# A change to a kernel

A Trainium2 kernel in raw Bass. Each change is traced through the code before it is run; then its result is given, and at the end why.

## The inputs

From the reference program:

~~~python
D_MODEL = 2048
BATCH = 1
SEQ = 256
DEPTH = 2
RET_HEADS = 4
RET_HEAD_DIM = D_MODEL // 8
RET_V_DIM = D_MODEL // 8
RET_W = RET_HEADS * RET_HEAD_DIM
RET_VW = RET_HEADS * RET_V_DIM
RET_CHUNK = 128
ROPE_BASE = 10000.0
LRU_W = D_MODEL // 2
LRU_BLOCKS = 8
LRU_BW = LRU_W // LRU_BLOCKS
LRU_CONV = 4
LRU_C = 8.0
MOBA_HEADS = 16
MOBA_HEAD_DIM = D_MODEL // MOBA_HEADS
MOBA_W = MOBA_HEADS * MOBA_HEAD_DIM
MOBA_BLOCK = 256
MOBA_TOPK = 3
MOBA_QCHUNK = 32
REL_BUCKETS = 32
REL_MAX_DIST = 128
D_FF = 11 * D_MODEL // 4
FFN_CONV = 3
EPS = 1e-6
EV_IN = 3 * RET_W + RET_VW + 2 * LRU_W
EV_CAT = RET_VW + LRU_W
OD_IN = 3 * MOBA_W
kernel_name = "hybrid_retention_rglru_moba_convffn"
_drawn_inputs = setup_inputs
def setup_inputs(seed: int = 0) -> dict:
    key = jax.random.key(seed)
    ks = jax.random.split(key, 24)
    ne = (DEPTH + 1) // 2
    no = DEPTH // 2
    f32 = jnp.float32
    def nrm(k, shape, fan):
        return jax.random.normal(k, shape, f32) * (fan ** -0.5)
    def gain(k, shape):
        return 1.0 + 0.02 * jax.random.normal(k, shape, f32)
    def small(k, shape):
        return 0.01 * jax.random.normal(k, shape, f32)
    u = jax.random.uniform(ks[11], (ne, LRU_W), f32, minval=0.9, maxval=0.999)
    p = u ** (1.0 / LRU_C)
    lam = jnp.log(p) - jnp.log1p(-p)
    return {
        "x": jax.random.normal(ks[0], (BATCH, SEQ, D_MODEL), f32),
        "norm_mix": gain(ks[1], (DEPTH, D_MODEL)),
        "norm_ffn": gain(ks[2], (DEPTH, D_MODEL)),
        "ev_w_in": nrm(ks[3], (ne, D_MODEL, EV_IN), D_MODEL),
        "ret_norm": gain(ks[4], (ne, RET_VW)),
        "lru_conv_w": nrm(ks[5], (ne, LRU_CONV, LRU_W), LRU_CONV),
        "lru_conv_b": small(ks[6], (ne, LRU_W)),
        "lru_w_a": nrm(ks[7], (ne, LRU_BLOCKS, LRU_BW, LRU_BW), LRU_BW),
        "lru_b_a": small(ks[8], (ne, LRU_W)),
        "lru_w_i": nrm(ks[9], (ne, LRU_BLOCKS, LRU_BW, LRU_BW), LRU_BW),
        "lru_b_i": small(ks[10], (ne, LRU_W)),
        "lru_lambda": lam,
        "ev_w_out": nrm(ks[12], (ne, EV_CAT, D_MODEL), EV_CAT),
        "od_w_in": nrm(ks[13], (no, D_MODEL, OD_IN), D_MODEL),
        "q_norm": gain(ks[14], (no, MOBA_HEAD_DIM)),
        "k_norm": gain(ks[15], (no, MOBA_HEAD_DIM)),
        "od_w_out": nrm(ks[16], (no, MOBA_W, D_MODEL), MOBA_W),
        "rel_bias": 0.1 * jax.random.normal(ks[17], (REL_BUCKETS, MOBA_HEADS), f32),
        "ffn_w_up": nrm(ks[18], (DEPTH, D_MODEL, 2 * D_FF), D_MODEL),
        "ffn_conv_w": nrm(ks[19], (DEPTH, FFN_CONV, 2 * D_FF), FFN_CONV),
        "ffn_conv_b": small(ks[20], (DEPTH, 2 * D_FF)),
        "ffn_w_down": nrm(ks[21], (DEPTH, D_FF, D_MODEL), D_FF),
    }
def setup_inputs(seed=0):
    import zlib
    import numpy as np
    out = dict(_drawn_inputs(seed))
    spreads = {}
    factors = {'norm_ffn': 2.71,
     'ret_norm': 6.013,
     'lru_conv_b': 2.689,
     'lru_b_a': 64.0,
     'lru_b_i': 54.247,
     'q_norm': 8.0,
     'k_norm': 8.0,
     'rel_bias': 26.333,
     'ffn_conv_b': 5.542}
    for name, (base, spread) in spreads.items():
        noise = np.random.default_rng([zlib.crc32(name.encode()), seed]).standard_normal(out[name].shape)
        drawn = base * np.exp(spread * noise) if base else spread * noise
        out[name] = __import__('jax').numpy.asarray(drawn.astype(out[name].dtype))
    for name, factor in factors.items():
        out[name] = (out[name] * factor).astype(out[name].dtype)
    return out
~~~

## The kernel

This version passes the check below. Parts that the changes do not touch are left out, as marked.

~~~python
import numpy as np
import concourse.bass as bass
from concourse import mybir
F32, F32R = mybir.dt.float32, mybir.dt.float32r
ALU, ACT, AX = mybir.AluOpType, mybir.ActivationFunctionType, mybir.AxisListType
P = 128
D = 2048
S = 256
KT = D // P
D_FF = 11 * D // 4
FT = D_FF // P
NB = 512
BT = NB // P
CT = 2
RING = 4
KC = KT // CT
FC = FT // CT
# ... lines 18 to 34 left out
EVEN_BLOCKS = [("xl", 0, 4096), ("xl", 1, 4608), ("gl", 0, 5120), ("gl", 1, 5632),
               ("q", 0, 0), ("k", 0, 1024), ("v", 0, 2048), ("g", 0, 3072),
               ("q", 1, 512), ("k", 1, 1536), ("v", 1, 2560), ("g", 1, 3584)]
ODD_BLOCKS = [(kind, i, at * D + i * NB) for i in range(4) for at, kind in enumerate("qkv")]
INB = len(EVEN_BLOCKS)
EVEN_GROUPS = [0, 1, 0, 1, 0, 0, 1, 0, 0, 1, 0, 1]
ODD_GROUPS = [0, 1, 0, 1, 1, 0, 1, 1, 0, 1, 1, 0]
RET_SCORE_BANK, RET_OUT_BANK = (4, 2), (6, 0)
ATT_BANK, QK_SUM_BANK = (0, 0, 0, 4), 2
LAYER_BLOCKS = INB + OUTB + 2 * PAIRS + OUTB
# ... lines 45 to 50 stand in the diff
        self.n_in = layer * LAYER_BLOCKS
        self.n_out = self.n_in + INB
        self.n_up = self.n_out + OUTB
        self.n_down = self.n_up + 2 * PAIRS
        self.q_in = layer * LAYER_TURNS
        self.q_out = self.q_in + INB * KC // RING
        self.q_up = self.q_out + OUTB * KC // RING
        self.q_down = self.q_up + 2 * PAIRS * KC // RING
        own_in = 10 if layer == 0 else 8
# ... lines 60 to 65 left out
class Steps:
    def __init__(self, eng, sem):
        self.eng, self.sem, self.base, self.n = eng, sem, 0, 0
    def __call__(self, instruction):
        self.n += 1
        instruction.then_inc(self.sem, 1)
    def sync(self):
        self.eng.wait_ge(self.sem, self.base + self.n)
def spread(ap, n):
    return bass.AP(ap.tensor, ap.offset, [ap.ap[0], [0, n], ap.ap[1]])
def build(nc, x_t, params, w_gates, rope, decay, rel_bias, buckets, identity,
# ... lines 77 to 81 left out
    def place(name, shape, dtype=F32, offset=None):
        size = int(np.prod(shape[1:])) * 4
        if offset is None:
# ... lines 85 to 87 left out
    raw, _ = place("raw", [P, RING, CT, NB])
    w_hi, _ = place("w_hi", [P, RING, CT, NB], F32R)
    w_lo, _ = place("w_lo", [P, RING, CT, NB], F32R)
    x_res, _ = place("x_res", [P, KT, S])
    xs, _ = place("xs", [P, KT, 2, S], F32R)
    act, act_at = place("act", [P, FT, 2, S], F32R)
    cross, _ = place("cross", [P, BT, S])
# ... lines 95 to 101 left out
    ones, _ = place("ones", [P, P])
# ... lines 103 to 108 left out
    def work(name, shape, offset=None):
        if offset is None:
# ... lines 111 to 117 left out
    lru_w, _ = work("lru_w", [P, BT, S])
# ... lines 119 to 131 left out
    aq, _ = work("aq", [P, 2, BT, S])
    ak, _ = work("ak", [P, 2, BT, S])
# ... lines 134 to 136 left out
    att_sq, _ = work("att_sq", [P, BT, S])
    rel_ext, _ = place("rel_ext", [P, HEADS], F32, act_at)
    bucket_t, _ = place("bucket_t", [P, 3 * P], F32, act_at + 64)
    line, _ = place("line", [P, 3 * P], F32, act_at + 64 + 3 * P * 4)
    bias_line = nc.dram_tensor("bias_line", (HEADS, 3 * P), F32, kind="Internal").ap()
    ps = nc.alloc_psum_tensor("ps", [P, 8, NB], F32)
    def sem(name):
        return nc.alloc_semaphore(name)
# ... lines 145 to 150 stand in the diff
    first_hi, first_lo, xs_hi, xs_lo = sem("first_hi"), sem("first_lo"), sem("xs_hi"), sem("xs_lo")
    squared, ss_added, ss_ready = sem("squared"), sem("ss_added"), sem("ss_ready")
    stat_summed, stat_read, stat_rsq, rstd_ready = sem("stat_summed"), sem("stat_read"), sem("stat_rsq"), sem("rstd_ready")
    dve_step, act_step = sem("dve_step"), sem("act_step")
    tap_first, conv_done, gelu_done = sem("tap_first"), sem("conv_done"), sem("gelu_done")
    prod_ready, act_hi, act_lo = sem("prod_ready"), sem("act_hi"), sem("act_lo")
    lam_abs, lam_exp, lru_c_ready = sem("lam_abs"), sem("lam_exp"), sem("lru_c_ready")
    line_done, line_copied, line_stored = sem("line_done"), sem("line_copied"), sem("line_stored")
    bias_loaded = sem("bias_loaded")
    xc_first, xc_ready = sem("xc_first"), sem("xc_ready")
    gelu_gl = sem("gelu_gl")
    gates_done, gates_read, lru_tanh, lru_sqrt = sem("gates_done"), sem("gates_read"), sem("lru_tanh"), sem("lru_sqrt")
    mix_prod, mix_hi, mix_lo = sem("mix_prod"), sem("mix_hi"), sem("mix_lo")
    rot_ready, gate_silu = sem("rot_ready"), sem("gate_silu")
    ret_scored, ret_s_ready, ret_out = sem("ret_scored"), sem("ret_s_ready"), sem("ret_out")
    ret_squared, ret_copied, ret_summed, ret_rsq, ret_stat_read = (
        sem("ret_squared"), sem("ret_copied"), sem("ret_summed"), sem("ret_rsq"), sem("ret_stat_read"))
    qk_squared, qk_summed, qk_rsq, qk_stat_read, qk_ready = (
        sem("qk_squared"), sem("qk_summed"), sem("qk_rsq"), sem("qk_stat_read"), sem("qk_ready"))
    scored, negmax_ready, exp_done, probs_ready = (
        sem("scored"), sem("negmax_ready"), sem("exp_done"), sem("probs_ready"))
    turned, turned_copied, pv_done = sem("turned"), sem("turned_copied"), sem("pv_done")
    stored = sem("stored")
# ... lines 174 to 176 left out
    def tiles(bank, n=4):
        return ps[:, bank:bank + (n + 1) // 2, :].rearrange("p b (u s) -> p (b u) s", s=S)[:, 0:n, :]
    def chunk_end(q, c):
        return RING * q + c + 1
    MIX_ORDER = ([4, 5, 6, 7, 0, 1, 2, 3], list(range(KC)))
# ... lines 182 to 184 left out
    def _(sp):
        def load(w, q, c, cols, rows):
            s = c % RING
            turn = q + c // RING
            if not (isinstance(turn, int) and turn == 0):
                sp.wait_ge(lo_ready, RING * (turn - 1) + s + 1)
            src = w[rows * CT * P:(rows + 1) * CT * P, cols].rearrange("(t p) n -> p t n", p=P)
            sp.dma_start(raw[:, s, :, :], src).then_inc(landed[s], 16)
        for ph in phases:
# ... lines 194 to 199 stand in the diff
                    load(w_out[l], ph.q_out + 2 * b, c, slice(b * NB, (b + 1) * NB), MIX_ORDER[l][c])
            with sp.Fori(0, PAIRS) as j:
                for half in range(2):
                    for c in range(KC):
                        load(w_up[l], ph.q_up + 4 * j + 2 * half, c, bass.ds(j * NB + half * D_FF, NB), c)
            for b in range(OUTB):
                for c in range(FC):
                    load(w_down[l], ph.q_down, FC * b + c, slice(b * NB, (b + 1) * NB), c)
    @block.gpsimd
    def _(pool):
        nc.gpsimd.memset(ones[:, :], 1.0).then_inc(consts_set, 1)
        pool.wait_ge(consts_set, 1)
        nc.gpsimd.memset(rel_ext[REL_BUCKETS:REL_BUCKETS + 1, :], MASKED).then_inc(consts_set, 1)
        pool.dma_start(rel_ext[0:REL_BUCKETS, :], rel_bias).then_inc(bias_tables_loaded, 16)
        pool.dma_start(bucket_t[0:REL_BUCKETS + 1, :], buckets).then_inc(bias_tables_loaded, 16)
        pool.wait_ge(x_loaded[3], 16)
# ... lines 216 to 222 left out
        pool.wait_ge(chunk_used, RING * LAYER_TURNS)
        hankel = bass.AP(bias_line.tensor, 0, [[1, P], [3 * P, HEADS], [1, S]])
        pool.dma_start(bias[:, :, :], hankel).then_inc(bias_loaded, 16)
        for b in range(OUTB):
            pool.wait_ge(acc_drained, phases[1].n_down + b + 1)
            pool.dma_start(out_t[:, b * BT:(b + 1) * BT, :], x_res[:, b * BT:(b + 1) * BT, :]).then_inc(stored, 16)
        pool.wait_ge(stored, 16 * OUTB)
    @block.scalar
    def _(eng):
        act_f = nc.scalar.activation
# ... lines 233 to 250 stand in the diff
            ins.then_inc(xs_hi, 1)
            eng.wait_ge(ss_added, 4 * norm + j)
            act_f(buf_g[:, :, :], x_res[:, j * BT:(j + 1) * BT, :], ACT.Square).then_inc(squared, 1)
        def split_x_pair(c):
            for t in range(CT * c, CT * (c + 1)):
                ins = act_f(xs[:, t, 0, :], x_res[:, t, :], ACT.Copy, scale=param("gain", t))
            ins.then_inc(first_hi, 1)
            if c % 2:
# ... lines 259 to 261 left out
                act_f(buf_g[:, :, :], x_res[:, j * BT:(j + 1) * BT, :], ACT.Square).then_inc(squared, 1)
        def residual(stage, j, n, used, group, norm):
            if stage == 2:
                copy_cross(n, used, group)
            if stage == 3 and norm is not None:
                eng.wait_ge(acc_drained, n + 1)
                split_x(j, norm)
        def stats(norm):
            eng.wait_ge(stat_read, norm + 1)
            act_f(stat_y, stat_v, ACT.Abs_reciprocal_sqrt).then_inc(stat_rsq, 1)
        def mlp_post(stage, ph, half, j):
            n, k = ph.n_up + 2 * j + half, ph.layer * 2 * PAIRS + 2 * j + half
            buf = buf_v if half else buf_g
            if stage == 2:
                copy_cross(n, chunk_end(ph.q_up + 4 * j + 2 * half, KC - 1), half)
            if stage == 3:
                eng.wait_ge(normed, ph.normed_up + 2 * j + half + 1)
                for t in range(BT):
                    w = conv_at(ph.layer, FFN_TAPS - 1, half, j, t)
                    b = conv_b_at(ph.layer, half, j, t)
                    ins = act_f(buf[:, t, :], h[:, t, :], ACT.Identity, scale=w, bias=b)
                ins.then_inc(tap_first, 1)
            if stage == 6 and half == 0:
                eng.wait_ge(conv_done, k + 1)
                act_f(buf_g[:, :, :], buf_g[:, :, :], ACT.Gelu_apprx_tanh).then_inc(gelu_done, 1)
            if stage == 7 and half == 1:
                g = ph.layer * PAIRS + j
                eng.wait_ge(prod_ready, g + 1)
                act_f(act[:, bass.ds(j * BT, BT), 0, :], buf_v[:, :, :], ACT.Copy).then_inc(act_hi, 1)
# ... lines 291 to 303 left out
        def lru_gates(stage, half):
# ... lines 305 to 308 left out
            if stage == 5:
                for t in range(BT):
                    ins = act_f(buf_v[:, t, :], tiles(6)[:, t, :], ACT.Sigmoid, bias=param("lru_b_i", half * BT + t))
                ins.then_inc(gates_read, 1)
            if stage == 6:
                step.sync()
                eng.wait_ge(lru_c_ready, 1)
                for t in range(BT):
                    c = half * BT + t
                    ins = act_f(lru_t[:, t, :], buf_g[:, t, :], ACT.Tanh, scale=lru_c[:, c:c + 1])
                ins.then_inc(lru_tanh, 1)
        def lru_root(half):
            eng.wait_ge(lru_tanh, half + 1)
            act_f(buf_g[:, :, :], lru_t[:, :, :], ACT.Sqrt, scale=-1.0).then_inc(lru_sqrt, 1)
        def mix_split(k, first_tile, src):
# ... lines 324 to 326 left out
            act_f(act[:, first_tile:first_tile + BT, 0, :], src, ACT.Copy).then_inc(mix_hi, 1)
        def gelu_branch(half):
            eng.wait_ge(normed, 3 + half)
            act_f(gl_gelu[:, half * BT:(half + 1) * BT, :], h[:, :, :], ACT.Gelu_apprx_tanh).then_inc(gelu_gl, 1)
        def silu_gate(grp):
            eng.wait_ge(normed, (7, 10)[grp])
            act_f(ret_gate[:, :, :], h[:, :, :], ACT.Silu).then_inc(gate_silu, 1)
        def ret_square(grp):
            eng.wait_ge(ret_out, grp + 1)
            act_f(ret_sq[:, :, :], tiles(RET_OUT_BANK[grp]), ACT.Square).then_inc(ret_squared, 1)
        def ret_rsqrt(grp):
            eng.wait_ge(ret_stat_read, grp + 1)
            act_f(buf_g[:, 0:2, :], buf_g[:, 2:4, :], ACT.Abs_reciprocal_sqrt).then_inc(ret_rsq, 1)
        def qk_square(i, is_k):
            src = ak if is_k else aq
            eng.wait_ge(normed, phases[1].normed_in + 2 * i + is_k + 1)
            act_f(att_sq[:, :, :], src[:, i % 2, :, :], ACT.Square).then_inc(qk_squared, 1)
        def qk_rsqrt(i, is_k):
            eng.wait_ge(qk_stat_read, 2 * i + is_k + 1)
            act_f(buf_g[:, :, :], buf_v[:, :, :], ACT.Abs_reciprocal_sqrt).then_inc(qk_rsq, 1)
        def exps(i, heads):
            eng.wait_ge(negmax_ready, i + 1)
            for b in heads:
                for r, part in enumerate((slice(0, P), slice(P, 3 * P))):
                    k = 2 * b + r
                    ins = act_f(probs[:, b, part], probs[:, b, part], ACT.Exp, bias=small[:, 1, k:k + 1],
                                accum_out=small[:, 2, k:k + 1])
            ins.then_inc(exp_done, 1)
        def copy_turned(i):
            eng.wait_ge(turned, i + 1)
            act_f(probs_t[:, :, :], ps[:, ATT_BANK[i]:ATT_BANK[i] + BT, 0:3 * P], ACT.Copy).then_inc(turned_copied, 1)
        def att_split(i):
            eng.wait_ge(pv_done, i + 1)
            act_f(act[:, i * BT:(i + 1) * BT, 0, :], tiles(ATT_BANK[i]), ACT.Copy).then_inc(mix_hi, 1)
# ... lines 361 to 367 stand in the diff
                lru_gates(stage, (2, 5).index(b))
            if b in (3, 6) and stage == 4:
                lru_root((3, 6).index(b))
            if b in (4, 7) and stage == 6:
                half = (4, 7).index(b)
                mix_split(half, 8 + half * BT, buf_v[:, :, :])
            if b in (3, 4) and stage == 3:
                gelu_branch(b - 3)
            if b in (8, 12) and stage == 3:
                silu_gate((8, 12).index(b))
            if (b, stage) in ((8, 4), (11, 4)):
# ... lines 379 to 391 stand in the diff
            if kind in (1, 2):
                if stage == 3:
                    qk_square(i, kind - 1)
                if stage == 5:
                    qk_rsqrt(i, kind - 1)
            if (b, stage) in ((3, 5), (6, 5), (9, 5), (12, 2)):
                exps(i - 1, (0, 1))
            if (b, stage) in ((3, 6), (6, 6), (9, 6), (12, 3)):
# ... lines 400 to 402 left out
            if (b, stage) in ((4, 7), (7, 7), (10, 7), (12, 5)):
                att_split((4, 7, 10, 12).index(b))
        for ph in phases:
            l = ph.layer
            post = odd_post if l else even_post
            for b in range(INB):
                for c in range(KC):
                    split(ph.q_in + 2 * b, c)
# ... lines 411 to 417 stand in the diff
                        residual(c, 3, phases[0].n_down + 3, RING * ph.q_in, 1, 2)
                    if (l, b, c) == (0, 0, 5):
                        eng.wait_ge(line_done, 1)
                        act_f(line[0:HEADS, :], ps[0:HEADS, 5, 0:3 * P], ACT.Copy).then_inc(line_copied, 1)
                    if (l, b, c) == (0, 1, 4):
                        eng.wait_ge(lam_abs, 1)
                        act_f(small[:, 1, :], small[:, 0, :], ACT.Exp, scale=-1.0).then_inc(lam_exp, 1)
                    post(b, c)
                    if (b, c) == (1, 0):
                        stats(2 * l)
            for b in range(OUTB):
                for c in range(KC):
                    split(ph.q_out + 2 * b, c)
                    if b == 0:
                        post(INB, c)
                    else:
                        residual(c, b - 1, ph.n_out + b - 1, RING * (ph.q_out + 2 * b), (b - 1) % 2, 2 * l + 1)
            for c in range(KC):
                split(ph.q_up, c)
                residual(c, 3, ph.n_out + 3, RING * ph.q_up, 1, 2 * l + 1)
            for c in range(KC):
# ... lines 439 to 442 left out
            with eng.Fori(1, PAIRS) as j:
                for c in range(KC):
                    split(ph.q_up + 4 * j, c)
                    mlp_post(c, ph, 1, j - 1)
                for c in range(KC):
                    split(ph.q_up + 4 * j + 2, c)
                    mlp_post(c, ph, 0, j)
            for b in range(OUTB):
                for c in range(FC):
                    split(ph.q_down, FC * b + c)
                    if b == 0:
                        mlp_post(c, ph, 1, PAIRS - 1)
                    else:
                        residual(c, b - 1, ph.n_down + b - 1, RING * ph.q_down + FC * b, (b - 1) % 2, None if l else 2)
        copy_cross(phases[1].n_down + 3, RING * 2 * LAYER_TURNS, 1)
# ... lines 458 to 468 stand in the diff
                    ins = mm(ps[:, bank, 0:S], w_lo[:, s, u, cols], rhs[:, 0:S], start=False, stop=last and u == CT - 1)
            ins.then_inc(chunk_used, 1)
        def chunk_values(q, c, group, first, last):
            s, turn = c % RING, q + c // RING
            pe.wait_ge(lo_ready, RING * turn + s + 1)
            for u in range(CT):
                for t in range(2):
                    x_hi, x_lo = (xs[:, CT * (c % KC) + u, a, t * P:(t + 1) * P] for a in range(2))
                    out = ps[:, 4 * group + t, :]
                    mm(out, x_hi, w_hi[:, s, u, :], start=first and u == 0, stop=False)
                    mm(out, x_hi, w_lo[:, s, u, :], start=False, stop=False)
                    ins = mm(out, x_lo, w_hi[:, s, u, :], start=False, stop=last and u == CT - 1)
            ins.then_inc(chunk_used, 1)
        def stats(norm):
            pe.wait_ge(ss_ready, norm + 1)
            mm(ps[:, 4, 0:S], ones[:, :], sumsq[:, :], start=True, stop=True)
            for t in range(2):
                ins = mm(ps[:, 4, S + t:S + t + 1], sumsq[:, t * P:(t + 1) * P], ones[:, 0:1], start=True, stop=True)
            ins.then_inc(stat_summed, 1)
        def lru_gate_products(half):
# ... lines 489 to 491 left out
            pe.wait_ge(acc_drained, (2, 4)[half])
# ... lines 493 to 497 left out
        def ret_scores(grp):
            pe.wait_ge(rot_ready, 2 * grp + 2)
            pe.wait_ge(acc_drained, (7, 9)[grp])
            for a in range(2):
                for keys, queries, to in ((slice(0, P), slice(0, S), slice(0, S)),
                                          (slice(P, S), slice(P, S), slice(S, S + P))):
                    for e in range(2):
                        ins = mm(ps[:, RET_SCORE_BANK[grp] + a, to], rk[:, 2 * a + e, keys], rq[:, 2 * a + e, queries],
# ... lines 506 to 510 left out
        def ret_values(grp):
            pe.wait_ge(ret_s_ready, grp + 1)
            pe.wait_ge(acc_drained, (6, 10)[grp] + 1)
            for a in range(2):
                for e in range(2):
                    cols = slice((2 * a + e) * P, (2 * a + e + 1) * P)
# ... lines 517 to 546 left out
        def scores(i):
            pe.wait_ge(qk_ready, 2 * i + 2)
            if i < 3:
                pe.wait_ge(acc_drained, phases[1].n_in + 3 * i + 3)
            for b in range(BT):
                q, k = aq[:, i % 2, b, :], ak[:, i % 2, b, :]
                mm(ps[:, ATT_BANK[i] + b, 0:P], q[:, 0:P], k[:, 0:P], start=True, stop=True)
                ins = mm(ps[:, ATT_BANK[i] + b, P:3 * P], q[:, P:S], k[:, 0:S], start=True, stop=True)
            ins.then_inc(scored, 1)
        def turn(i):
            pe.wait_ge(probs_ready, i + 1)
            for b in range(BT):
                for r in range(3):
                    part = slice(r * P, (r + 1) * P)
                    ins = nc.tensor.transpose(ps[:, ATT_BANK[i] + b, part], probs[:, b, part], ident[:, :])
            ins.then_inc(turned, 1)
        def att_values(i):
            pe.wait_ge(turned_copied, i + 1)
            pe.wait_ge(acc_drained, phases[1].n_in + 3 * i + 3)
            for b in range(BT):
                cols = slice(b * P, (b + 1) * P)
                ins = weighted_values(tiles(ATT_BANK[i])[:, b, :], av[:, i % 2], cols, probs_t[:, b, :])
            ins.then_inc(pv_done, 1)
        def odd_extra(b, c):
            i, kind = b // 3, b % 3
            if kind in (1, 2) and c == 3:
                qk_sums(i, kind - 1)
            if (b, c) in ((3, 3), (6, 3), (9, 3), (12, 0)):
                scores(i - 1)
            if (b, c) in ((4, 0), (7, 0), (10, 0), (12, 4)):
                turn((4, 7, 10, 12).index(b))
            if (b, c) in ((4, 6), (7, 6), (10, 6), (12, 5)):
                att_values((4, 7, 10, 12).index(b))
            if (b, c) in ((5, 0), (8, 0), (11, 0)):
                pe.wait_ge(mix_lo, 4 + i)
        def bias_line_product():
            pe.wait_ge(consts_set, 2)
            pe.wait_ge(bias_tables_loaded, 16 * 2)
            mm(ps[0:HEADS, 5, 0:3 * P], rel_ext[0:REL_BUCKETS + 1, :], bucket_t[0:REL_BUCKETS + 1, :],
               start=True, stop=True).then_inc(line_done, 1)
        for ph in phases:
            l = ph.layer
            extra = odd_extra if l else even_extra
            blocks, groups = (ODD_BLOCKS, ODD_GROUPS) if l else (EVEN_BLOCKS, EVEN_GROUPS)
            for b in range(INB):
                for c in range(KC):
                    extra(b, c)
                    if b == 0 and l == 0:
                        pe.wait_ge(first_lo, c + 1)
                    if b == 0 and l and c % 2 == 0:
                        pe.wait_ge(xs_lo, 4 * (2 * l - 1) + c // 2 + 1)
                    if b == 0 and c == 7:
# ... lines 599 to 614 stand in the diff
                        extra(INB, c)
                    if c == 0:
                        pe.wait_ge(acc_drained, ph.n_out + (b if b == 0 and l else b - 1))
                    if (l, b, c) == (0, 0, 0):
                        pe.wait_ge(ret_copied, 2)
                        pe.wait_ge(ret_stat_read, 2)
                    kt = CT * MIX_ORDER[l][c]
                    if b == 0 and c % 2 == 0:
                        pe.wait_ge(mix_lo, 4 * l + c // 2 + 1)
                    chunk_products(ph.q_out + 2 * b, c, act, kt, b % 2, c == 0, c == KC - 1)
            for half in range(2):
                for c in range(KC):
                    if half == 0 and c % 2 == 0:
                        pe.wait_ge(xs_lo, 4 * (2 * l) + c // 2 + 1)
                    if c == 0:
                        pe.wait_ge(acc_drained, ph.n_up + half - 1)
                    if half == 0 and c == 7:
                        pe.wait_ge(acc_drained, ph.n_up)
# ... lines 633 to 635 left out
                    chunk_products(ph.q_up + 2 * half, c, xs, CT * c, half, c == 0, c == KC - 1)
            with pe.Fori(1, PAIRS) as j:
                for half in range(2):
                    pe.wait_ge(acc_drained, ph.n_up + 2 * j + half - 1)
                    for c in range(KC):
                        chunk_products(ph.q_up + 4 * j + 2 * half, c, xs, CT * c, half, c == 0, c == KC - 1)
            for b in range(OUTB):
                pe.wait_ge(acc_drained, ph.n_down + b - 1)
                for c in range(FC):
                    if b == 0 and c % 2 == 0:
                        pe.wait_ge(act_lo, PAIRS * l + c // 2 + 1)
                    chunk_products(ph.q_down, FC * b + c, act, CT * c, b % 2, c == 0, c == FC - 1)
    @block.vector
    def _(eng):
        v = nc.vector
        stt, tt, ts = v.scalar_tensor_tensor, v.tensor_tensor, v.tensor_scalar
        step = Steps(eng, dve_step)
        def split(q, c):
# ... lines 654 to 663 stand in the diff
        def drain_values(n, used, group, dst):
            eng.wait_ge(chunk_used, used)
            step.sync()
            step(ts(dst[:, 0, :], ps[:, 4 * group, :], rstd[:, S:S + 1], None, ALU.mult))
            ts(dst[:, 1, :], ps[:, 4 * group + 1, :], rstd[:, S + 1:S + 2], None, ALU.mult).then_inc(acc_drained, 1)
            eng.wait_ge(acc_drained, n + 1)
        def add_residual(j, n, n_cross, group):
            eng.wait_ge(cross_copied, n_cross)
            x = x_res[:, j * BT:(j + 1) * BT, :]
            step.sync()
            step(tt(x, x, cross[:, :, :], ALU.add))
            step.sync()
            tt(x, x, ps[:, 4 * group:4 * group + 4, 0:S], ALU.add).then_inc(acc_drained, 1)
            eng.wait_ge(acc_drained, n + 1)
        def split_x(j, norm):
            eng.wait_ge(xs_hi, 4 * (norm - 1) + j + 1)
            for t in range(j * BT, (j + 1) * BT):
                ins = stt(out=xs[:, t, 1, :], in0=x_res[:, t, :], scalar=param("gain", norm * KT + t),
                          in1=xs[:, t, 0, :].bitcast(F32), op0=ALU.mult, op1=ALU.subtract)
            ins.then_inc(xs_lo, 1)
        def split_x_pair(c):
            eng.wait_ge(first_hi, c + 1)
            for t in range(CT * c, CT * (c + 1)):
                ins = stt(out=xs[:, t, 1, :], in0=x_res[:, t, :], scalar=param("gain", t),
                          in1=xs[:, t, 0, :].bitcast(F32), op0=ALU.mult, op1=ALU.subtract)
            ins.then_inc(first_lo, 1)
        def sum_squares(j, norm):
# ... lines 691 to 694 left out
            dst = sumsq[:, :] if j == 0 else stat_sum
            v.tensor_reduce(dst, buf_g[:, :, :].rearrange("p t s -> p s t"), AX.X, ALU.add).then_inc(ss_added, 1)
            eng.wait_ge(ss_added, 4 * norm + j + 1)
            if j:
                ins = tt(sumsq[:, :], sumsq[:, :], stat_sum, ALU.add)
# ... lines 700 to 704 left out
        def residual(stage, j, n, n_cross, group, norm):
            if stage == 2:
                add_residual(j, n, n_cross, group)
            if stage == 4 and norm is not None:
                split_x(j, norm)
            if stage == 5 and norm is not None:
# ... lines 711 to 717 left out
        def stats(norm):
            eng.wait_ge(stat_summed, norm + 1)
            step.sync()
            ts(stat_v, ps[:, 4, 0:S + 2], 1.0 / D, EPS, ALU.mult, ALU.add).then_inc(stat_read, 1)
            eng.wait_ge(stat_read, norm + 1)
        def stats_newton(norm):
            eng.wait_ge(stat_rsq, norm + 1)
            newton(stat_y, stat_v, rstd[:, :])
            stt(out=rstd[:, :], in0=rstd[:, :], scalar=1.5, in1=stat_y, op0=ALU.add, op1=ALU.mult).then_inc(rstd_ready, 1)
            eng.wait_ge(rstd_ready, norm + 1)
        def mlp_post(stage, ph, half, j):
            n, k = ph.n_up + 2 * j + half, ph.layer * 2 * PAIRS + 2 * j + half
            buf = buf_v if half else buf_g
            if stage == 2:
                drain_normed(n, ph.cross_up + 2 * j + half + 1, ph.normed_up + 2 * j + half + 1, half, h[:, :, :])
# ... lines 733 to 746 left out
            if half and stage >= 6:
                g = ph.layer * PAIRS + j
                if stage == 6:
                    eng.wait_ge(gelu_done, g + 1)
                    tt(buf_v[:, :, :], buf_v[:, :, :], buf_g[:, :, :], ALU.mult).then_inc(prod_ready, 1)
                    eng.wait_ge(prod_ready, g + 1)
                if stage == 7:
                    eng.wait_ge(act_hi, g + 1)
                    tiles_j = bass.ds(j * BT, BT)
                    tt(act[:, tiles_j, 1, :], buf_v[:, :, :], act[:, tiles_j, 0, :].bitcast(F32),
# ... lines 757 to 761 left out
        def lru_constant(part):
            lam = par[:, PARAM_AT["lru_lambda"]:PARAM_AT["lru_lambda"] + 8]
            a, y, s, z = (small[:, k, :] for k in range(4))
            if part == 0:
                step(ts(z, lam, -1.0, None, ALU.mult))
                step.sync()
                tt(a, lam, z, ALU.max).then_inc(lam_abs, 1)
            if part == 1:
                eng.wait_ge(lam_exp, 1)
                step(ts(s, y, 2.0, None, ALU.add))
                step.sync()
                step(v.reciprocal(a, s))
                step.sync()
                step(tt(s, a, y, ALU.mult))
                step.sync()
                step(tt(y, s, s, ALU.mult))
                step.sync()
                step(ts(a, y, 2.0 / (2 * LOG1P_TERMS - 1), 2.0 / (2 * LOG1P_TERMS - 3), ALU.mult, ALU.add))
            for k in {2: range(LOG1P_TERMS - 3, 3, -1), 3: range(3, -1, -1)}.get(part, ()):
                step.sync()
                step(tt(a, a, y, ALU.mult))
                step.sync()
                step(ts(a, a, 2.0 / (2 * k + 1), None, ALU.add))
            if part == 3:
                step(ts(z, z, 0.0, None, ALU.max))
                step.sync()
                step(tt(a, a, s, ALU.mult))
                step.sync()
                step(tt(a, a, z, ALU.add))
                step.sync()
                ts(lru_c[:, :], a, -4.0, None, ALU.mult).then_inc(lru_c_ready, 1)
        def lru_conv(stage, half):
# ... lines 794 to 797 left out
            step.sync()
            for t in range(BT):
                k = half * BT + t
                ins = stt(out=xc[:, k, back:S], in0=h[:, t, 0:S - back], scalar=param("lru_conv_w", tap * 8 + k),
                          in1=xc[:, k, back:S], op0=ALU.mult, op1=ALU.add)
                if t < BT - 1 or tap:
                    step(ins)
            if tap == 0:
# ... lines 806 to 818 stand in the diff
                step(stt(out=lru_t[:, :, :], in0=lru_t[:, :, :], scalar=1.0, in1=lru_w[:, :, :], op0=ALU.add, op1=ALU.mult))
        def lru_scan(stage, half):
            if stage == 3:
                step.sync()
                step(stt(out=buf_g[:, :, :], in0=buf_g[:, :, :], scalar=2.0, in1=lru_w[:, :, :], op0=ALU.mult, op1=ALU.mult))
                eng.wait_ge(gates_read, half + 1)
                step.sync()
                step(tt(buf_g[:, :, :], buf_g[:, :, :], buf_v[:, :, :], ALU.mult))
            if stage == 4:
                step.sync()
                step(tt(buf_g[:, :, :], buf_g[:, :, :], xc[:, half * BT:(half + 1) * BT, :], ALU.mult))
            if stage == 5:
                step.sync()
                for t in range(BT):
                    step(v.tensor_tensor_scan(buf_v[:, t, :], lru_t[:, t, :], buf_g[:, t, :], 0.0, ALU.mult, ALU.add))
            if stage == 6:
                eng.wait_ge(gelu_gl, half + 1)
                step.sync()
                tt(buf_v[:, :, :], buf_v[:, :, :], gl_gelu[:, half * BT:(half + 1) * BT, :], ALU.mult).then_inc(mix_prod, 1)
            if stage == 7:
                mix_split(half, 8 + half * BT, buf_v[:, :, :])
        def mix_split(k, first_tile, src):
            eng.wait_ge(mix_hi, k + 1)
            part = act[:, first_tile:first_tile + BT, :, :]
            tt(part[:, :, 1, :], src, part[:, :, 0, :].bitcast(F32), ALU.subtract).then_inc(mix_lo, 1)
            eng.wait_ge(mix_lo, k + 1)
        def rotate(stage, k, dst):
            if stage == 5:
                if k == 0:
                    eng.wait_ge(work_loaded, 16 * 4)
                step(tt(rot_a[:, :, :], h[:, :, :], spread(rope_t[:, 0, :], BT), ALU.mult))
                step(tt(rot_b[:, :, :], h[:, :, :], spread(rope_t[:, 1, :], BT), ALU.mult))
            if stage == 7:
                a, b, d = (m[:, :, :].rearrange("p (h u) s -> p h u s", u=2) for m in (rot_a, rot_b, dst))
                step.sync()
                step(tt(d[:, :, 0, :], a[:, :, 0, :], b[:, :, 1, :], ALU.subtract))
                tt(d[:, :, 1, :], b[:, :, 0, :], a[:, :, 1, :], ALU.add).then_inc(rot_ready, 1)
                eng.wait_ge(rot_ready, k + 1)
        def ret_decay(grp):
            eng.wait_ge(ret_scored, grp + 1)
            step.sync()
            for a in range(2):
                d = decay_t[:, 2 * grp + a, :]
                step(tt(ret_s[:, a, 0:S], ps[:, RET_SCORE_BANK[grp] + a, 0:S], d, ALU.mult))
                ins = tt(ret_s[:, a, S:S + P], ps[:, RET_SCORE_BANK[grp] + a, S:S + P], d[:, 0:P], ALU.mult)
# ... lines 864 to 870 left out
        def ret_norm(stage, grp):
            y, x, t = buf_g[:, 0:2, :], buf_g[:, 2:4, :], buf_v[:, 0:2, :]
            if stage == 0:
# ... lines 874 to 876 left out
                ts(x, tiles(RET_SCORE_BANK[grp], 2), 1.0 / RET_DIM, EPS, ALU.mult, ALU.add).then_inc(ret_stat_read, 1)
                eng.wait_ge(ret_stat_read, grp + 1)
            elif stage == 1:
                eng.wait_ge(ret_rsq, grp + 1)
                newton(y, x, t)
                step(stt(out=y, in0=t, scalar=1.5, in1=y, op0=ALU.add, op1=ALU.mult))
            elif stage == 2:
# ... lines 884 to 887 left out
            elif stage == 3:
                eng.wait_ge(gate_silu, grp + 1)
                step.sync()
                tt(ret_o[:, :, :], ret_o[:, :, :], ret_gate[:, :, :], ALU.mult).then_inc(mix_prod, 1)
            else:
                mix_split(2 + grp, grp * BT, ret_o[:, :, :])
        def even_post(b, stage):
            ph = phases[0]
            if b and stage == drain_stage(EVEN_GROUPS, b):
                kind = EVEN_BLOCKS[b - 1][0]
                if kind == "v":
                    drain_values(b - 1, RING * (ph.q_in + 2 * b), EVEN_GROUPS[b - 1], rv)
# ... lines 900 to 909 stand in the diff
            if b in (4, 7):
                lru_scan(stage, (4, 7).index(b))
            if b in (5, 6, 9, 10) and stage in (5, 7):
                k = (5, 6, 9, 10).index(b)
                rotate(stage, k, rk if k % 2 else rq)
            if (b, stage) in ((7, 7), (11, 1)):
                ret_decay((7, 11).index(b))
            if (b, stage) in ((8, 4), (11, 5)):
                ret_copy((8, 11).index(b))
            if (b, stage) in ((8, 7), (11, 6)):
                ret_norm(0, (8, 11).index(b))
            if (b, stage) in ((9, 0), (11, 7)):
# ... lines 922 to 928 stand in the diff
        def h_free(b):
            last = EVEN_BLOCKS[b - 2][0] if b >= 2 else None
            if b == 1:
                return
            if last == "xl":
                eng.wait_ge(xc_first, (2, 3).index(b) + 1)
            if last == "gl":
                eng.wait_ge(gelu_gl, (4, 5).index(b) + 1)
            if last == "g":
                eng.wait_ge(gate_silu, 1)
        def qk_norm(part, i, is_k):
            k = 2 * i + is_k
            y, x, t = buf_g[:, :, :], buf_v[:, :, :], att_sq[:, :, :]
            dst = (ak if is_k else aq)[:, i % 2, :, :]
            if part == 0:
                eng.wait_ge(qk_summed, k + 1)
                step.sync()
                ts(x, tiles(QK_SUM_BANK), 1.0 / HEAD_DIM if is_k else 1.0, EPS if is_k else EPS * HEAD_DIM,
                   ALU.mult, ALU.add).then_inc(qk_stat_read, 1)
                eng.wait_ge(qk_stat_read, k + 1)
            if part == 1:
                eng.wait_ge(qk_rsq, k + 1)
                newton(y, x, t)
            if part == 2:
                step.sync()
                step(stt(out=y, in0=t, scalar=1.5, in1=y, op0=ALU.add, op1=ALU.mult))
                step.sync()
                stt(out=dst, in0=dst, scalar=param("k_norm" if is_k else "q_norm"), in1=y,
                    op0=ALU.mult, op1=ALU.mult).then_inc(qk_ready, 1)
                eng.wait_ge(qk_ready, k + 1)
        def logits(i):
# ... lines 960 to 963 left out
            for b in range(BT):
                for r, (part, n_keys) in enumerate(((slice(0, P), P), (slice(P, 3 * P), S))):
# ... lines 966 to 968 left out
                    step(v.tensor_tensor_reduce(out=probs[:, b, part], in0=ps[:, ATT_BANK[i] + b, part], in1=tab, scale=1.0,
                                                scalar=-3e38, op0=ALU.add, op1=ALU.max, accum_out=small[:, 0, k:k + 1]))
            step.sync()
            ts(small[:, 1, :], small[:, 0, :], -1.0, None, ALU.mult).then_inc(negmax_ready, 1)
        def normalise(i):
            eng.wait_ge(exp_done, 2 * i + 2)
            step(v.reciprocal(small[:, 3, :], small[:, 2, :]))
            step.sync()
            for b in range(BT):
                for r, part in enumerate((slice(0, P), slice(P, 3 * P))):
                    k = 2 * b + r
                    ins = ts(probs[:, b, part], probs[:, b, part], small[:, 3, k:k + 1], None, ALU.mult)
                    if k < 2 * BT - 1:
                        step(ins)
            ins.then_inc(probs_ready, 1)
            eng.wait_ge(probs_ready, i + 1)
        def odd_post(b, stage):
            ph = phases[1]
            if b and stage == drain_stage(ODD_GROUPS, b):
                kind, i, _ = ODD_BLOCKS[b - 1]
                if kind == "v":
                    drain_values(ph.n_in + b - 1, RING * (ph.q_in + 2 * b), ODD_GROUPS[b - 1], av[:, i % 2])
# ... lines 991 to 997 stand in the diff
            if (b, stage) in ((3, 4), (6, 4), (9, 4), (12, 2)):
                logits(i - 1)
            if (b, stage) in ((3, 7), (6, 7), (9, 7), (12, 3)):
                normalise(i - 1)
            if (b, stage) in ((4, 7), (7, 7), (10, 7), (12, 5)):
                k = (4, 7, 10, 12).index(b)
                eng.wait_ge(mix_hi, 4 + k + 1)
                part = act[:, k * BT:(k + 1) * BT, :, :]
                tt(part[:, :, 1, :], tiles(ATT_BANK[k]), part[:, :, 0, :].bitcast(F32), ALU.subtract).then_inc(mix_lo, 1)
        eng.wait_ge(const_loaded, 16)
        for ph in phases:
            l = ph.layer
            post = odd_post if l else even_post
            for b in range(INB):
                for c in range(KC):
                    split(ph.q_in + 2 * b, c)
# ... lines 1014 to 1017 left out
                    if (l, b, c) in ((0, 1, 3), (0, 1, 7), (0, 2, 0), (0, 2, 1)):
                        lru_constant(((1, 3), (1, 7), (2, 0), (2, 1)).index((b, c)))
# ... lines 1020 to 1026 left out
            for b in range(OUTB):
                for c in range(KC):
                    split(ph.q_out + 2 * b, c)
                    if b == 0:
                        post(INB, c)
                    else:
                        residual(c, b - 1, ph.n_out + b - 1, ph.cross_out + b, (b - 1) % 2, 2 * l + 1)
            for c in range(KC):
# ... lines 1035 to 1038 left out
            for c in range(KC):
# ... lines 1040 to 1044 left out
            with eng.Fori(1, PAIRS) as j:
                step.base = (j - 1) * per_pair
                for c in range(KC):
# ... lines 1048 to 1078 left out
    return rope, decay.transpose(1, 0, 2).astype(np.float32), buckets, np.eye(P, dtype=np.float32)
# ... lines 1080 to 1106 left out
~~~

## The check

Each version is built for the chip and then run in the instruction-level simulator with its race detector on. The run must end, and the outputs must be finite and agree with the reference within bounds. A version can fail by a data race, a semaphore race, a deadlock, NaN or inf, wrong values, a read of memory that it has not written, or a refusal by the build. The simulator fills memory that was never written with NaN and refuses most reads of bytes that still belong to an earlier tile.

## Change 1, to the kernel above

~~~diff
--- before.py
+++ after.py
@@ -45,6 +45,7 @@
 LAYER_TURNS = (INB * KC + OUTB * KC + 2 * PAIRS * KC + OUTB * FC) // RING
 def drain_stage(groups, b):
     return 1 if b < INB and groups[b] == groups[b - 1] else 2
+HALVED = [(l, b) for l, groups in enumerate((EVEN_GROUPS, ODD_GROUPS)) for b in range(1, INB) if groups[b] == groups[b - 1]]
 class Phase:
     def __init__(self, layer):
         self.layer = layer
@@ -145,6 +146,8 @@
     landed = [sem(f"landed{s}") for s in range(RING)]
     hi_ready, lo_ready, chunk_used = sem("hi_ready"), sem("lo_ready"), sem("chunk_used")
     cross_copied, acc_drained, normed = sem("cross_copied"), sem("acc_drained"), sem("normed")
+    cross_half, half_drained = sem("cross_half"), sem("half_drained")
+    first_loaded = sem("first_loaded")
     x_loaded = [sem(f"x_loaded{j}") for j in range(4)]
     const_loaded, bias_tables_loaded, work_loaded = sem("const_loaded"), sem("bias_tables_loaded"), sem("work_loaded")
     consts_set = sem("consts_set")
@@ -194,6 +197,8 @@
             l = ph.layer
             for b, (_, _, col) in enumerate(ODD_BLOCKS if l else EVEN_BLOCKS):
                 for c in range(KC):
+                    if (l, b, c) == (0, 0, 1):
+                        sp.dma_start(x_res[:, 0:CT, :], x_t[:, 0:CT, :]).then_inc(first_loaded, 16)
                     load(w_in[l], ph.q_in + 2 * b, c, slice(col, col + NB), c)
             for b in range(OUTB):
                 for c in range(KC):
@@ -233,18 +238,26 @@
         step = Steps(eng, act_step)
         eng.dma_start(par[:, :], params).then_inc(const_loaded, 16)
         for j in range(4):
-            eng.dma_start(x_res[:, j * BT:(j + 1) * BT, :], x_t[:, j * BT:(j + 1) * BT, :]).then_inc(x_loaded[j], 16)
+            part = slice(j * BT if j else CT, (j + 1) * BT)
+            eng.dma_start(x_res[:, part, :], x_t[:, part, :]).then_inc(x_loaded[j], 16)
+        eng.wait_ge(consts_set, 1)
+        step(act_f(cross[:, 0, 0:P], ones[:, :], ACT.Copy))
+        step.sync()
         def split(q, c):
             s, turn = c % RING, q + c // RING
             eng.wait_ge(landed[s], 16 * (turn + 1))
             if not (isinstance(turn, int) and turn == 0):
                 eng.wait_ge(chunk_used, RING * (turn - 1) + s + 1)
             act_f(w_hi[:, s, :, :], raw[:, s, :, :], ACT.Copy).then_inc(hi_ready, 1)
-        def copy_cross(n, used, group):
+        def copy_cross(n, used, group, halved=False):
             eng.wait_ge(chunk_used, used)
             if not (isinstance(n, int) and n == 0):
                 eng.wait_ge(acc_drained, n)
-            act_f(cross[:, :, :], ps[:, 4 * group:4 * group + 4, S:2 * S], ACT.Copy).then_inc(cross_copied, 1)
+            if halved:
+                act_f(cross[:, 0:2, :], ps[:, 4 * group:4 * group + 2, S:2 * S], ACT.Copy).then_inc(cross_half, 1)
+                act_f(cross[:, 2:4, :], ps[:, 4 * group + 2:4 * group + 4, S:2 * S], ACT.Copy).then_inc(cross_copied, 1)
+            else:
+                act_f(cross[:, :, :], ps[:, 4 * group:4 * group + 4, S:2 * S], ACT.Copy).then_inc(cross_copied, 1)
         def split_x(j, norm):
             for t in range(j * BT, (j + 1) * BT):
                 ins = act_f(xs[:, t, 0, :], x_res[:, t, :], ACT.Copy, scale=param("gain", norm * KT + t))
@@ -361,7 +374,7 @@
         def even_post(b, stage):
             ph = phases[0]
             if b and stage == drain_stage(EVEN_GROUPS, b) and EVEN_BLOCKS[b - 1][0] != "v":
-                copy_cross(b - 1, RING * (ph.q_in + 2 * b), EVEN_GROUPS[b - 1])
+                copy_cross(b - 1, RING * (ph.q_in + 2 * b), EVEN_GROUPS[b - 1], (0, b) in HALVED)
             if b in (1, 2) and stage == 3:
                 lru_conv_first(b - 1)
             if b in (2, 5):
@@ -379,13 +392,13 @@
                 ret_square((8, 11).index(b))
             if (b, stage) in ((8, 7), (11, 7)):
                 ret_rsqrt((8, 11).index(b))
-            if (b, stage) in ((9, 3), (12, 4)):
+            if (b, stage) in ((9, 4), (12, 4)):
                 grp = (9, 12).index(b)
                 mix_split(2 + grp, grp * BT, ret_o[:, :, :])
         def odd_post(b, stage):
             ph = phases[1]
             if b and stage == drain_stage(ODD_GROUPS, b) and ODD_BLOCKS[b - 1][0] != "v":
-                copy_cross(ph.n_in + b - 1, RING * (ph.q_in + 2 * b), ODD_GROUPS[b - 1])
+                copy_cross(ph.n_in + b - 1, RING * (ph.q_in + 2 * b), ODD_GROUPS[b - 1], (1, b) in HALVED)
             i, kind = b // 3, b % 3
             if b in (4, 7, 10) and stage == 3:
                 copy_turned(i - 1)
@@ -411,7 +424,9 @@
                     if (l, b) == (0, 0):
                         if c == 0:
                             eng.wait_ge(const_loaded, 16)
-                        if c % 2 == 0:
+                        if c == 0:
+                            eng.wait_ge(first_loaded, 16)
+                        if c == 1 or c % 2 == 0 and c:
                             eng.wait_ge(x_loaded[c // 2], 16)
                         split_x_pair(c)
                     if b == 0 and l:
@@ -458,11 +473,13 @@
     @block.tensor
     def _(pe):
         mm = nc.tensor.matmul
-        def chunk_products(q, c, src, kt, group, first, last):
+        def chunk_products(q, c, src, kt, group, first, last, drained=None):
             s, turn = c % RING, q + c // RING
             pe.wait_ge(lo_ready, RING * turn + s + 1)
             for u in range(CT):
                 for m in range(BT):
+                    if drained is not None and (u, m) == (0, BT // 2):
+                        pe.wait_ge(acc_drained, drained)
                     bank, cols = 4 * group + m, slice(m * P, (m + 1) * P)
                     rhs = src[:, kt + u, :, :].rearrange("p a s -> p (a s)")
                     mm(ps[:, bank, :], w_hi[:, s, u, cols], rhs, start=first and u == 0, stop=False)
@@ -599,16 +616,21 @@
                         stats(2 * l)
                     if (l, b, c) == (0, 0, 2):
                         bias_line_product()
-                    group = groups[b]
+                    group, drained = groups[b], None
                     if c == 0 and (l or EVEN_GROUPS.index(group) < b):
                         same = [k for k in range(b) if groups[k] == group]
-                        pe.wait_ge(acc_drained, ph.n_in + (same[-1] + 1 if same else group - 1))
+                        before = ph.n_in + (same[-1] + 1 if same else group - 1)
+                        if (l, b) in HALVED:
+                            pe.wait_ge(half_drained, HALVED.index((l, b)) + 1)
+                            drained = before
+                        else:
+                            pe.wait_ge(acc_drained, before)
                     if b == 1 and c == 0:
                         pe.wait_ge(stat_read, 2 * l + 1)
                     if blocks[b][0] == "v":
                         chunk_values(ph.q_in + 2 * b, c, group, c == 0, c == KC - 1)
                     else:
-                        chunk_products(ph.q_in + 2 * b, c, xs, CT * c, group, c == 0, c == KC - 1)
+                        chunk_products(ph.q_in + 2 * b, c, xs, CT * c, group, c == 0, c == KC - 1, drained)
             for b in range(OUTB):
                 for c in range(KC):
                     if b == 0:
@@ -654,10 +676,19 @@
             s, turn = c % RING, q + c // RING
             eng.wait_ge(hi_ready, RING * turn + s + 1)
             tt(w_lo[:, s, :, :], raw[:, s, :, :], w_hi[:, s, :, :].bitcast(F32), ALU.subtract).then_inc(lo_ready, 1)
-        def drain_normed(n, n_cross, n_normed, group, dst):
-            eng.wait_ge(cross_copied, n_cross)
-            step.sync()
-            tt(dst, ps[:, 4 * group:4 * group + 4, 0:S], cross[:, :, :], ALU.add).then_inc(acc_drained, 1)
+        def drain_normed(n, n_cross, n_normed, group, dst, halved=None):
+            if halved in HALVED:
+                k = HALVED.index(halved) + 1
+                eng.wait_ge(cross_half, k)
+                step.sync()
+                tt(dst[:, 0:2, :], ps[:, 4 * group:4 * group + 2, 0:S], cross[:, 0:2, :], ALU.add).then_inc(half_drained, 1)
+                eng.wait_ge(cross_copied, n_cross)
+                tt(dst[:, 2:4, :], ps[:, 4 * group + 2:4 * group + 4, 0:S], cross[:, 2:4, :], ALU.add).then_inc(acc_drained, 1)
+                eng.wait_ge(half_drained, k)
+            else:
+                eng.wait_ge(cross_copied, n_cross)
+                step.sync()
+                tt(dst, ps[:, 4 * group:4 * group + 4, 0:S], cross[:, :, :], ALU.add).then_inc(acc_drained, 1)
             eng.wait_ge(acc_drained, n + 1)
             tt(dst, dst, spread(rstd[:, 0:S], BT), ALU.mult).then_inc(normed, 1)
             eng.wait_ge(normed, n_normed)
@@ -806,13 +837,13 @@
                 ins.then_inc(xc_ready, 1)
                 eng.wait_ge(xc_ready, half + 1)
         def lru_decay(stage, half):
-            if stage == 4:
+            if stage == 3:
                 eng.wait_ge(lru_tanh, half + 1)
                 step.sync()
                 step(ts(lru_w[:, :, :], lru_t[:, :, :], -1.0, 1.0, ALU.mult, ALU.add))
-            if stage >= 4:
-                step.sync()
-                step(v.reciprocal(lru_w[:, stage - 4, :], lru_w[:, stage - 4, :]))
+            if stage >= 3:
+                step.sync()
+                step(v.reciprocal(lru_w[:, stage - 3, :], lru_w[:, stage - 3, :]))
             if stage == 0:
                 eng.wait_ge(lru_sqrt, half + 1)
                 step.sync()
@@ -900,10 +931,10 @@
                 else:
                     values_before = sum(x[0] == "v" for x in EVEN_BLOCKS[:b])
                     h_free(b)
-                    drain_normed(b - 1, b - values_before, b - values_before, EVEN_GROUPS[b - 1], h[:, :, :])
+                    drain_normed(b - 1, b - values_before, b - values_before, EVEN_GROUPS[b - 1], h[:, :, :], (0, b))
             if b in (1, 2) and stage in (4, 5, 6):
                 lru_conv(stage, b - 1)
-            if b in (3, 6) and stage >= 4:
+            if b in (3, 6) and 3 <= stage <= 6:
                 lru_decay(stage, (3, 6).index(b))
             if b in (4, 7) and stage == 0:
                 lru_decay(stage, (4, 7).index(b))
@@ -922,7 +953,7 @@
                 ret_norm(1, (9, 11).index(b))
             if (b, stage) in ((9, 1), (12, 0)):
                 ret_norm(2, (9, 12).index(b))
-            if (b, stage) in ((9, 2), (12, 3)):
+            if (b, stage) in ((9, 3), (12, 3)):
                 ret_norm(3, (9, 12).index(b))
             if (b, stage) in ((9, 4), (12, 5)):
                 ret_norm(4, (9, 12).index(b))
@@ -991,7 +1022,7 @@
                 else:
                     k = 2 * i + (kind == "k") + 1
                     drain_normed(ph.n_in + b - 1, ph.cross_in + k, ph.normed_in + k, ODD_GROUPS[b - 1],
-                                 (ak if kind == "k" else aq)[:, i % 2, :, :])
+                                 (ak if kind == "k" else aq)[:, i % 2, :, :], (1, b))
             i, kind = b // 3, b % 3
             if kind in (1, 2) and stage in (4, 6, 7):
                 qk_norm((4, 6, 7).index(stage), i, kind - 1)
~~~

### Trace

1. The diff in order:
 - `HALVED`, built from the group tables.
 - New semaphores `cross_half`, `half_drained`, `first_loaded`.
 - SP loads `x_res[:, 0:CT]` between weight chunks 0 and 1.
 - ACT's first x load shrinks to tiles 2..3, and a small copy of `ones` into `cross[:, 0, 0:P]` is added.
 - `copy_cross` may copy in two halves.
 - The ACT `mix_split` of group 0 moves from (9,3) to (9,4).
 - ACT's waits on x change for c = 0 and 1.
 - `chunk_products` gains a wait before m = 2, and PE waits on `half_drained` at c = 0.
 - `drain_normed` gains a halved form.
 - `lru_decay` moves from stages 4..7 to 3..6.
 - `ret_norm(3)` moves from (9,2) to (9,3).

2. `HALVED` by hand. EVEN_GROUPS is 0,1,0,1,0,0,1,0,0,1,0,1, with equal neighbours at b = 5 and 8. ODD_GROUPS is 0,1,0,1,1,0,1,1,0,1,1,0, giving b = 4, 7, 10. The list is (0,5),(0,8),(1,4),(1,7),(1,10), so k runs 1..5 in program order. Drained blocks b-1 are even 4 ("q"), 7 ("g") and odd 3, 6, 9 (all "q"). None is "v", so each takes `copy_cross` and `drain_normed`. The blocks that start are even 5 "k", 8 "q" and odd 4, 7, 10 "k". All go through `chunk_products`, so the `drained` wait is never lost in `chunk_values`.

3. Do the new semaphores count correctly? ACT increments `cross_half` once per listed block, in the list's order. DVE waits for it at k and increments `half_drained` to k. PE waits for `HALVED.index + 1`, the same k. `cross_copied` and `acc_drained` still rise once per drain, on the second half. The counts of later waits therefore stand, and each semaphore has one incrementing engine.

4. PSUM at (0,5), group 0. ACT copies columns 256..511 of banks 0,1, then of banks 2,3. DVE adds banks 0,1 after `cross_half` 1 and increments `half_drained`. PE then writes banks 0,1 while ACT or DVE may read 2,3. PE reaches m = 2 at u = 0 only after `pe.wait_ge(acc_drained, drained)`. Here `same[-1]` is 4, so the value is n_in + 5 = 5, which is the count after draining block 4. That increment follows `cross_copied`, so both readers of banks 2,3 have finished. At (1,4), group 1, the banks are 4,5 then 6,7, and the value is n_in + 4. At (1,10) it is n_in + 10. No bank is shared at one time. The Trainium skill's PSUM page makes bank × quadrant the unit of collision, and distinct banks do not collide.

5. Does a full-width start on banks 0,1 disturb banks 2,3? A start clears the written bits of its own 2 KiB bank only, by the same page. At u = 1 all four banks accumulate, after both waits. Closed.

6. Can the moved wait form a cycle? DVE drains at stage 1, after `split(q, 1)`. That needs `hi_ready` from ACT for chunk 1. ACT needs `landed` and a `chunk_used` value from the previous turn, already posted by block b-1. `copy_cross` wants RING*(q_in + 2b), exactly the chunks through block b-1. Neither engine needs chunk 0 of block b to be finished. At (4,0) in the odd layer `turn(0)` precedes the half wait and needs `probs_ready` from (3,7), which is earlier on DVE. No cycle.

7. Is `cross` overwritten under the first-half reader? The next `copy_cross` waits for `acc_drained` at its n, incremented by the second DVE add. The first add is earlier in the same queue, and the skill's queue text calls VectorE strict FIFO. DVE also executes `eng.wait_ge(half_drained, k)` before the `normed` multiply, but the next ACT copy does not wait for `normed`.

8. Following that further: the next copy additionally waits for `chunk_used` through block b. PE started that block only after `half_drained` k, so `chunk_used` at the end of block b carries the completion of the first add. The `cross` rewrite is ordered without any assumption on DVE completion.

9. DVE read after write: `tt(dst, dst, spread(...))` follows waits for both `half_drained` k and `acc_drained` n+1, covering tiles 0:2 and 2:4. The earlier `step.sync()` stands before the first write of `dst`. `h_free(5)` still waits for `gelu_gl` 2. At b = 8 the last block is "v", and `h` was last read by `rotate` steps on DVE, covered by the sync.

10. Who fills `x_res` tiles 0..15? SP: 0..1 on `first_loaded`; ACT j=0: `slice(CT, 4)` = 2..3; j=1..3: 4..7, 8..11, 12..15. ACT waits at c = 0 for `first_loaded`, c = 1 for `x_loaded[0]` (1 // 2 = 0), c = 2, 4, 6 for indices 1, 2, 3. At c = 3, 5, 7 the tiles lie in blocks already awaited. The Square over block 0 comes after c = 1's wait. DVE follows `first_hi`. Every byte is written once and awaited.

11. Startup copy: `ones` is set by Pool's first memset, and `consts_set` reaches 2 only after Pool has itself waited for 1, so a wait for 1 means that memset. Pool needs nothing from ACT there. Shapes are [128,128] both sides. `step.sync()` completes the write before any `copy_cross`, and `act_step` has this counter's own count, now one higher throughout.

12. `lru_decay`: DVE at (3,3) waits for `lru_tanh` 1, posted by ACT at (2,6). Stages 3,4,5,6 invert `lru_w[:, 0..3]`, four tiles, and `3 <= stage <= 6` matches. Stage 0 of b = 4 skips both conditions. ACT's Sqrt at (3,4) only reads `lru_t`, as DVE does at stage 3. The second half at (6,3) waits for `lru_tanh` 2 from (5,6). DVE had finished reading the first half's `lru_w` at (4,3). Could `lru_w` share space with something live until stage 4? The placement lines are left out; among printed uses, `rotate` last reads at (5,7) and next writes at (6,5), outside the newly covered stage. The number of `step` calls is unchanged, so the later loop base is intact.

13. Retention shift: DVE (9,3) multiplies and posts `mix_prod`; ACT splits at (9,4); DVE (9,4) `ret_norm(4)` waits for `mix_hi` 3. ACT's `split` at (9,4) needs slot 0 reused after chunk 0, which needs `lo_ready` already posted. `ret_gate` is next written at (12,3), `ret_o` (the buffer `rot_b`) by `rotate` at (9,5), which DVE reaches only after the `mix_hi` 3 wait at (9,4). At (9,2) the drain writes `h`, whose silu reader `h_free(9)` awaits. Nothing overwrites the moved operands.

14. Weighing: three semaphores are added to about 77, and no buffer is added. Each new compute operand is an ordinary fp32 SBUF or PSUM access on ACT or DVE. The riskiest new access is PE writing banks 4g+0,1 while banks 4g+2,3 are still being drained. `pe.wait_ge(acc_drained, drained)` before m = 2 closes it. The remaining doubt is the hidden work-area layout. The forecast is a pass.

Verdict before the run: it passes the check (chance of passing: 92 in 100).

### Result

The version passed the check.

## Why change 1 passed

A near version failed with a semaphore race:

~~~text
SemaphoreRace: Activation (I-1300) waits for semaphore $112 x_loaded0 >= 16, which can be met by SP (I-94) (incremented it to 16) and also by Activation (I-1289) (incremented it to 32): on hardware the wait may pass after either.
~~~

From that version to this one:

~~~diff
--- before.py
+++ after.py
@@ -148,4 +148,5 @@
     cross_copied, acc_drained, normed = sem("cross_copied"), sem("acc_drained"), sem("normed")
     cross_half, half_drained = sem("cross_half"), sem("half_drained")
+    first_loaded = sem("first_loaded")
     x_loaded = [sem(f"x_loaded{j}") for j in range(4)]
     const_loaded, bias_tables_loaded, work_loaded = sem("const_loaded"), sem("bias_tables_loaded"), sem("work_loaded")
@@ -198,5 +199,5 @@
                 for c in range(KC):
                     if (l, b, c) == (0, 0, 1):
-                        sp.dma_start(x_res[:, 0:CT, :], x_t[:, 0:CT, :]).then_inc(x_loaded[0], 16)
+                        sp.dma_start(x_res[:, 0:CT, :], x_t[:, 0:CT, :]).then_inc(first_loaded, 16)
                     load(w_in[l], ph.q_in + 2 * b, c, slice(col, col + NB), c)
             for b in range(OUTB):
@@ -425,8 +426,6 @@
                             eng.wait_ge(const_loaded, 16)
                         if c == 0:
-                            eng.wait_ge(x_loaded[0], 16)
-                        elif c == 1:
-                            eng.wait_ge(x_loaded[0], 16 * 2)
-                        elif c % 2 == 0:
+                            eng.wait_ge(first_loaded, 16)
+                        if c == 1 or c % 2 == 0 and c:
                             eng.wait_ge(x_loaded[c // 2], 16)
                         split_x_pair(c)
~~~

The initial load of `x_res` is now split between two queues. SP moves tiles 0..1 with `.then_inc(first_loaded, 16)`. Activation moves tiles 2..3 with `.then_inc(x_loaded[j], 16)` for j = 0. At c = 0 Activation runs `eng.wait_ge(first_loaded, 16)`, and only SP's one DMA increments that semaphore. At c = 1 it waits for `x_loaded[0]` at 16, and only its own DMA increments that one. Each wait has a single source.

In the near version SP's DMA also incremented `x_loaded[0]`, and c = 0 waited for 16 on it. Two DMAs of 16 each fed one semaphore. The message says so: the wait for `x_loaded0 >= 16` "can be met by SP (I-94)" and "also by Activation (I-1289)". If Activation's DMA landed first, `split_x_pair(0)` could read tiles 0..1 before SP's data. The near version's second wait, for 32, needs both full increments; the message names only the 16.

The deciding rule, two unordered sources for one threshold, comes from the message. The DMA page of the Trainium skill supports it: completion is not ordered between DMAs, and two in flight on one semaphore can fill each other's count. That stale read is not run on a chip.

The trace in hindsight. The forecast was right. Step 10 decided the place where the near version broke: it ties tiles 0..1 to `first_loaded` and tiles 2..3 to `x_loaded[0]`, and places the waits at c = 0 and c = 1. It tests that every byte is awaited, but never asks whether another increment can meet the wait; step 3's single-source count covers only the half-drain semaphores. Step 12 rested on left-out placement lines for `lru_w`; the simulator pass shows no conflict there in the simulator. Step 14's doubt about the work-area layout is settled to the same extent. Its choice of riskiest access, the half-drained PSUM banks, is a judgement that no near run tested.

To carry over. When an initial load is split over two issuing queues, list every DMA that increments each semaphore and check that no wait for a partial count can be met by the other queue's DMA.
